# A change to a kernel

A Trainium2 kernel in raw Bass for eight cores. Each change is traced through the code before it is run; then its result is given, and at the end why.

## The inputs

From the reference program:

~~~python
D_MODEL = 1024
BATCH = 1
SEQ = 1024
DEPTH = 1
HY_WIDTH = 768
HY_ORDER = 2
HY_SHORT_CONV = 3
HY_EMB_DIM = 33
HY_FILTER_HIDDEN = 64
HY_FAST_DECAY = 0.3
HY_SLOW_DECAY = 1.5
HY_DECAY_TARGET = 1e-2
HY_MOD_SHIFT = 0.0
HEAD_DIM = 64
HEADS_PER_GROUP = 8
DILATED_GROUPS = ((128, 1), (512, 4), (2048, 16))
N_GROUPS = 3
AT_HEADS = N_GROUPS * HEADS_PER_GROUP
AT_QKV = AT_HEADS * HEAD_DIM
AT_WIDTH = HEADS_PER_GROUP * HEAD_DIM
BAND_BLOCK = 64
NORM_EPS = 1e-6
NEG_INF = -1e30
IN_COLS = 3 * HY_WIDTH + HY_WIDTH + 3 * AT_QKV + AT_WIDTH + 2 * D_MODEL
kernel_name = 'hybrid_hyena_dilated_attn_encoder_block'
_drawn_inputs = setup_inputs
def setup_inputs(seed: int = 0) -> dict:
    key = jax.random.key(seed)
    ks = jax.random.split(key, 20)
    f32 = jnp.float32
    def nrm(k, shape, scale):
        return jax.random.normal(k, shape, f32) * scale
    return {
        'x': nrm(ks[0], (BATCH, SEQ, D_MODEL), 1.0),
        'norm_g': 1.0 + nrm(ks[1], (DEPTH, D_MODEL), 0.05),
        'w_in': nrm(ks[2], (DEPTH, D_MODEL, IN_COLS), D_MODEL ** -0.5),
        'b_in': nrm(ks[3], (DEPTH, IN_COLS), 0.02),
        'conv_w': nrm(ks[4], (DEPTH, HY_SHORT_CONV, 3 * HY_WIDTH), HY_SHORT_CONV ** -0.5),
        'conv_b': nrm(ks[5], (DEPTH, 3 * HY_WIDTH), 0.02),
        'hf_w1': nrm(ks[6], (DEPTH, HY_EMB_DIM, HY_FILTER_HIDDEN), HY_EMB_DIM ** -0.5),
        'hf_b1': nrm(ks[7], (DEPTH, HY_FILTER_HIDDEN), 0.02),
        'hf_w2': nrm(ks[8], (DEPTH, HY_FILTER_HIDDEN, HY_FILTER_HIDDEN), HY_FILTER_HIDDEN ** -0.5),
        'hf_b2': nrm(ks[9], (DEPTH, HY_FILTER_HIDDEN), 0.02),
        'hf_w3': nrm(ks[10], (DEPTH, HY_FILTER_HIDDEN, HY_FILTER_HIDDEN), HY_FILTER_HIDDEN ** -0.5),
        'hf_b3': nrm(ks[11], (DEPTH, HY_FILTER_HIDDEN), 0.02),
        'hf_w4': nrm(ks[12], (DEPTH, HY_FILTER_HIDDEN, HY_ORDER * 2 * HY_WIDTH), 0.02),
        'hf_freq': 1.0 + nrm(ks[13], (DEPTH, HY_FILTER_HIDDEN), 0.05),
        'hy_skip': nrm(ks[14], (DEPTH, HY_ORDER, HY_WIDTH), 0.1),
        'q_norm_g': 1.0 + nrm(ks[15], (DEPTH, HEAD_DIM), 0.05),
        'k_norm_g': 1.0 + nrm(ks[16], (DEPTH, HEAD_DIM), 0.05),
        'w_hy_out': nrm(ks[17], (DEPTH, HY_WIDTH, D_MODEL), HY_WIDTH ** -0.5),
        'w_at_out': nrm(ks[18], (DEPTH, AT_WIDTH, D_MODEL), AT_WIDTH ** -0.5),
        'w_out': nrm(ks[19], (DEPTH, D_MODEL, D_MODEL), D_MODEL ** -0.5),
    }
def setup_inputs(seed=0):
    import zlib
    import numpy as np
    out = dict(_drawn_inputs(seed))
    spreads = {}
    factors = {'hf_b1': 4.566,
     'hf_b2': 4.061,
     'hf_b3': 3.887,
     'q_norm_g': 8.0,
     'k_norm_g': 8.0,
     'hf_freq': 2.681}
    for name, (base, spread) in spreads.items():
        noise = np.random.default_rng([zlib.crc32(name.encode()), seed]).standard_normal(out[name].shape)
        drawn = base * np.exp(spread * noise) if base else spread * noise
        out[name] = jnp.asarray(drawn.astype(out[name].dtype))
    for name, factor in factors.items():
        out[name] = (out[name] * factor).astype(out[name].dtype)
    return out
~~~

## The kernel

This version passes the check below. Parts that the changes do not touch are left out, as marked.

~~~python
from contextlib import ExitStack
import concourse.bass as bass
from concourse import mybir
F32 = mybir.dt.float32
F32R = mybir.dt.float32r
ACT = mybir.ActivationFunctionType
ALU = mybir.AluOpType
CORES = 8
P = 128
D = 1024
S = 1024
KT = D // P
# ... lines 13 to 40 left out
        self.nc, self.at, self.end = nc, start, end
# ... lines 42 to 49 left out
def sems(ctx, nc, *names):
    return [ctx.enter_context(nc.semaphore(n)) for n in names]
class Panels:
    ELEMS = 2048
    def __init__(self, ctx, nc, name, arena, sources, raw, more=None):
# ... lines 55 to 61 left out
        self.loaded = sems(ctx, nc, *[f"{name}_loaded{b}" for b in range(self.n_raw)])
        self.high_done, self.low_done = sems(ctx, nc, f"{name}_high", f"{name}_low")
# ... lines 64 to 69 left out
    def load(self, eng, u):
        b = u % self.n_raw
        if u >= self.n_raw:
            eng.wait_ge(self.low_done, u - self.n_raw + 1)
        src = self.sources[u]
        eng.dma_start(self.raw[b][:].rearrange("p (k n) -> p k n", k=src.shape[1]), src).then_inc(self.loaded[b], 16)
# ... lines 76 to 80 left out
    def low(self, dve, u):
        dve.wait_ge(self.high_done, u + 1)
        dve.tensor_tensor(self.slot(u)[:, 1, :], self.raw[u % self.n_raw][:], self.slot(u)[:, 0, :].bitcast(F32),
                          ALU.subtract).then_inc(self.low_done, 1)
# ... lines 85 to 90 left out
def normalise(nc, ps, keep, arena, io):
# ... lines 92 to 100 left out
    with ExitStack() as ctx:
        x_in = sems(ctx, nc, *[f"x_in{t}" for t in range(RING)])
        gain_in, table_in, rows_clear, rows_ready, cols_full, cols_kept = sems(
            ctx, nc, "gain_in", "table_in", "rows_clear", "rows_ready", "cols_full", "cols_kept")
        squared, mean_done, root_done, rstd_done, scaled, turned, x_high, x_low = sems(
            ctx, nc, "squared", "mean_done", "root_done", "rstd_done", "x_scaled", "x_turned", "x_high", "x_low")
        bank = lambda t: ps[:, 2 * (t % 3):2 * (t % 3) + 2, :].rearrange("p a (k n) -> p (a k) n", n=P)
        with nc.Block() as block:
# ... lines 109 to 159 left out
            def _(dve):
                def mean(t):
                    dve.wait_ge(squared, t + 1)
                    dve.tensor_scalar(stat[:, 1, t:t + 1], stat[:, 0, t:t + 1], 1.0 / D, EPS, ALU.mult, ALU.add).then_inc(mean_done, 1)
# ... lines 164 to 170 left out
                def low(t):
                    _, dst, col = tiles[t]
                    dve.wait_ge(x_high, t + 1)
                    dve.tensor_tensor(dst[1][:, :, col:col + P], bank(t), dst[0][:, :, col:col + P].bitcast(F32),
                                      ALU.subtract).then_inc(x_low, 1)
# ... lines 176 to 212 left out
def hyena_in(nc, ps, keep, arena, io, v_tok, x1_tok):
# ... lines 214 to 226 left out
    with ExitStack() as ctx:
        tok_out = sems(ctx, nc, "tok_out0", "tok_out1")
        proj_done, bank_free, z_clear, z_ready, conv_step, conv_done, turned, tok_ready, gate_ready, mul_done = sems(
            ctx, nc, "proj_done", "bank_free", "z_clear", "z_ready", "conv_step", "conv_done", "turned", "tok_ready",
            "gate_ready", "mul_done")
        mask_in, mlp_clear, mlp_in, mlp_prod, mlp_step, mlp_done = sems(
            ctx, nc, "mask_in", "mlp_clear", "mlp_in", "mlp_prod", "mlp_step", "mlp_done")
        with nc.Block() as block:
# ... lines 235 to 343 left out
            def _(dve):
                def taps(n, out, sources, count):
                    tap = [cols_p[:, n + 18 * j:n + 18 * j + 1] for j in range(3)]
                    shift = cols_p[:, ROW_CONV_B + n:ROW_CONV_B + n + 1]
                    dve.tensor_scalar(out, sources[0], tap[0], shift, ALU.mult, ALU.add).then_inc(conv_step, 1)
                    dve.wait_ge(conv_step, count + 1)
                    dve.scalar_tensor_tensor(out, sources[1], tap[1], out, ALU.mult, ALU.add).then_inc(conv_step, 1)
                    dve.wait_ge(conv_step, count + 2)
                    dve.scalar_tensor_tensor(out, sources[2], tap[2], out, ALU.mult, ALU.add).then_inc(conv_done, 1)
# ... lines 353 to 366 left out
                def mlp_layer(n):
# ... lines 368 to 375 left out
                    next_step(dve.tensor_scalar(arg_x[:], src, cols_p[:, ROW_HF + n:ROW_HF + n + 1], cols_p[:, ROW_HF + 3:ROW_HF + 4],
                                                ALU.add, ALU.mult))
                    next_step(dve.tensor_scalar(turns[:], arg_x[:], INV_2PI, ROUND, ALU.mult, ALU.add))
                    next_step(dve.tensor_scalar(turns[:], turns[:], -ROUND, None, ALU.add))
                    for part in TWO_PI:
                        next_step(dve.scalar_tensor_tensor(arg_x[:], turns[:], -part, arg_x[:], ALU.mult, ALU.add))
# ... lines 382 to 411 left out
def own_inputs(nc, ps, keep, arena, later, io):
# ... lines 413 to 443 left out
    with ExitStack() as ctx:
        [bias_in] = sems(ctx, nc, "row_bias_in")
        eps_ready, qk_full, qk_kept, sq_ready, sum_full, root_ready, recip, normed, row_full, row_kept, gate_done = sems(
            ctx, nc, "eps_ready", "qk_full", "qk_kept", "qk_sq_ready", "qk_sum_full", "qk_root_ready", "qk_recip", "qk_normed",
            "row_full", "row_kept", "gate_done")
        [half_used] = sems(ctx, nc, "half_used")
# ... lines 450 to 459 left out
        with nc.Block() as block:
# ... lines 461 to 555 left out
            def _(dve):
# ... lines 557 to 572 left out
                for job, (kind, n) in enumerate(ROW_JOBS):
# ... lines 574 to 577 left out
                    for i in range(first_row[job], first_row[job + 1]):
                        dst = val[:, i, :] if kind == "v" else gate_of(n)
                        dve.wait_ge(row_full, i + 1)
                        dve.tensor_tensor(dst, ps[:, i % 8, :], bias[:], ALU.add).then_inc(row_kept, 1)
def attention(nc, ps, keep, arena, io, fetch_next):
# ... lines 583 to 592 left out
    with ExitStack() as ctx:
        table_in = sems(ctx, nc, "alibi_in0", "alibi_in1")
        sc_full, sc_ready, neg_ready, exp_done, pt_full, pt_kept, pv_done, rden_ready, o_ready, ot_full, ot_high, ot_low = sems(
            ctx, nc, "sc_full", "sc_ready", "neg_ready", "exp_done", "pt_full", "pt_kept", "pv_done", "rden_ready", "o_ready",
            "ot_full", "ot_high", "ot_low")
        with nc.Block() as block:
# ... lines 599 to 661 left out
            def _(dve):
                def mask_scores(e):
# ... lines 664 to 667 left out
                    dve.tensor_tensor_reduce(sc[:, e % 2, :], ps[:, 2 * (e % 2):2 * (e % 2) + 2, :].rearrange("p a n -> p (a n)"),
                                             table[:, e % 2, :], 0.125, -3e38, ALU.add, ALU.max, stat[:, 0, e:e + 1]).then_inc(sc_ready, 1)
# ... lines 670 to 688 left out
                dve.tensor_tensor(o_low[:].rearrange("p a n -> p (a n)"), ps[:, 0, :], o_high[:].rearrange("p a n -> p (a n)").bitcast(F32),
                                  ALU.subtract).then_inc(ot_low, 1)
# ... lines 691 to 693 left out
class MixInputs:
    def __init__(self, ctx, nc, low, io, v_tok, x1_tok):
# ... lines 696 to 699 left out
        self.folded = low.take("filter_folded", [P, 4, 2, 2, CH])
        self.dec = low.take("decay_chunk", [P, 4, 4, CH])
        self.tapped = low.take("filter_taps", [P, 2, 2, 2, 2, CH])
# ... lines 703 to 712 left out
        self.dft_in, self.w4_in, self.dec_in, self.v_in, self.x1_in = sems(ctx, nc, "dft_in", "w4_in", "dec_in", "v_in", "x1_in")
    def load_dec(self, eng, c):
        eng.dma_start(self.dec[:].rearrange("p a b c -> p (a b c)"), self.io["decay"][c]).then_inc(self.dec_in, 16)
    def load_v(self, eng, c):
        eng.dma_start(self.v[:].rearrange("p j c -> p (j c)"), self.v_tok[c].rearrange("(a b) n -> b a n", b=8)).then_inc(self.v_in, 16)
    def load_x1(self, eng, c):
        eng.dma_start(self.x1[:].rearrange("p j c -> p (j c)"), self.x1_tok[c].rearrange("(a b) n -> b a n", b=8)).then_inc(self.x1_in, 16)
    def load_first(self, eng):
        for d in range(2):
            eng.dma_start(self.w4[64 * d:64 * d + HD], self.io["hf_w4"].rearrange("k (o d c) -> k d o c", o=2, d=2)[:, d]).then_inc(self.w4_in, 16)
        eng.dma_start(self.w4z[0:HD], self.io["w4_zero"]).then_inc(self.w4_in, 16)
        eng.dma_start(self.w4z[HD:HD + 1], self.io["hy_skip"].rearrange("a o c -> a (o c)")).then_inc(self.w4_in, 16)
        self.load_dec(eng, 0)
        eng.dma_start(self.dft[:], self.io["dft"]).then_inc(self.dft_in, 16)
        self.load_v(eng, 0)
        self.load_x1(eng, 0)
        eng.dma_start(self.inv_own1[:], self.io["inv_own1"]).then_inc(self.dft_in, 16)
        eng.dma_start(self.inv_own2[:], self.io["inv_own2"]).then_inc(self.dft_in, 16)
def mix_period(step, k):
    c, b, f, e = k, k + 1, k + 2, k + 3
    def of(n, name, *args):
        if 0 <= n < CHUNKS:
            step(name, n, *args)
    of(c, "last", 0)
    of(c, "last", 1)
    of(f, "filter", 0)
    of(c, "first", 1, 0)
    of(f, "taps", 2)
    of(f, "filter", 1)
    of(c, "first", 1, 1)
    of(f, "taps", 3)
    of(b, "second", 0, 0)
    of(f, "filter", 2)
    of(b, "second", 0, 1)
    of(f, "filter", 3)
    of(b, "inverse", 0)
    of(b, "second", 0, 2)
    of(b, "second", 0, 3)
    of(f, "first", 0, 0)
    of(f, "first", 0, 1)
    of(b, "inverse", 1)
    of(c, "second", 1, 0)
    of(e, "taps", 0)
    of(c, "second", 1, 1)
    for g in range(2):
        of(f, "spectrum", g)
    of(c, "second", 1, 2)
    for g in range(2, 4):
        of(f, "spectrum", g)
    of(c, "second", 1, 3)
    of(e, "taps", 1)
    for g in range(4, 6):
        of(f, "spectrum", g)
    of(c, "own")
    for g in range(6, 8):
        of(f, "spectrum", g)
    of(c, "own_last")
def mix_steps(step):
    step("zero", 0)
    for k in range(-3, CHUNKS):
        mix_period(step, k)
def mix_counts():
    nth, before, seen = {}, {}, {}
    def count(*step):
        before[step] = dict(seen)
        seen[step[0]] = seen.get(step[0], 0) + 1
        nth[step] = seen[step[0]]
    mix_steps(count)
    return nth, lambda name, *step: before[step].get(name, 0)
def hyena_mix(nc, ps, keep, high, mix, panels):
    h_t, x2g = keep["h_t"], keep["x2g"]
    y_high, y_low = keep["y_parts"]
    dft, inv_own1, inv_own2, spectra, ybuf, filt = mix.dft, mix.inv_own1, mix.inv_own2, mix.spectra, mix.ybuf, mix.filt
    v, x1, dec, w4, w4z, tapped, stage_f, folded = mix.v, mix.x1, mix.dec, mix.w4, mix.w4z, mix.tapped, mix.stage_f, mix.folded
    dft_in, w4_in, dec_in, v_in, x1_in = mix.dft_in, mix.w4_in, mix.dec_in, mix.v_in, mix.x1_in
    stage_d = high.take("stage_data", [P, NJ, 2, CH])
    mids = (mix.mid_a, high.take("data_mid_b", [P, NM, CH]))
    mid_t = high.take("data_mid_t", [P, NM, CH])
    back = high.take("data_back", [P, NJ, 2, CH])
    u = high.take("u_chunk", [P, NJ, CH])
    prods = high.take("products", [P, 2, 4, 2 * CH])
    own_rows = high.take("own_rows", [P, 4, P])
    y_own = high.take("y_own", [P, P])
    zero = high.take("zero_taps", [1, 2, HY])
    half = lambda t: slice(64 * t, 64 * t + 64)
    m1 = lambda j, h, t: dft[half(t), j, half(h)]
    m2 = lambda kind, c: dft[:, 8 + kind, half(c)]
    i1 = lambda kind, c, side: dft[half(side), 11 + 2 * kind + c, :]
    i2 = lambda j, h, t: dft[half(t), 15 + j, half(h)]
    QUADS = [(t, h, t if h == 0 else 1 - t) for h in range(2) for t in range(2)]
    flat = lambda ap: ap.rearrange("p a c -> p (a c)") if len(ap.shape) == 3 else ap.rearrange("p a b c -> p (a b c)")
    slots = lambda n: slice(2 * (n % 2), 2 * (n % 2) + 2)
    first_bank = lambda o, n: ((0, 2), (6, 4))[o][n]
    kept = lambda c: slice(0, 2) if c % 2 == 0 else slice(0, 3, 2)
# ... lines 807 to 814 stand in the diff
        back_in = sems(ctx, nc, *[f"back_in{j}" for j in range(NJ)])
        d_full, d_kept, x_full, prod_done, y_done, i_full, i_kept, r_full, r_used = sems(
            ctx, nc, "d_full", "d_kept", "x_full", "prod_done", "y_done", "i_full", "i_kept", "r_full", "r_used")
        own_full, own_kept, own_done, y_ready, y_high_done, y_low_done = sems(
            ctx, nc, "own_full", "own_kept", "own_done", "y_ready", "y_high_done", "y_low_done")
        def regroup_class(eng, c, o, n, classes):
            eng.wait_ge(d_kept, nth["first", c, o, n])
            if n == 0 and c:
                eng.wait_ge(x_full, nth["second", c - 1, o, 3])
            for j in range(4 * n, 4 * n + 4):
                if j in classes:
                    eng.dma_start(mids[o][class_rows(j)].rearrange("q m c -> q (m c)"), flat(stage_d[:, j:j + 1])).then_inc(sent_d[j], 16)
        def regroup_time(eng, c, classes):
            eng.wait_ge(i_kept, 2 * c + 2)
            if c:
                eng.wait_ge(r_full, 2 * c)
# ... lines 831 to 836 stand in the diff
                eng.wait_ge(k_full, 8 * c)
            eng.dma_start(filt[class_rows(j)].rearrange("q m o c -> q (m o c)"), flat(stage_f[:, j])).then_inc(sent_f[j], 16)
        with nc.Block() as block:
            @block.sync
            def _(sync):
                def taps(c, n):
                    if n == 3 and c + 1 < CHUNKS:
                        sync.wait_ge(taps_ready, 4 * c + 4)
                        mix.load_dec(sync, c + 1)
                def last(c, n):
                    if n == 1 and c + 1 < CHUNKS:
                        sync.wait_ge(r_used, 2 * c + 2)
                        mix.load_x1(sync, c + 1)
                def first(c, o, n):
                    regroup_class(sync, c, o, n, EVEN)
                    if o == 0 and n == 1 and c + 1 < CHUNKS:
                        sync.wait_ge(d_full, nth["first", c, 0, 1])
                        mix.load_v(sync, c + 1)
                def inverse(c, s):
                    if s == 1:
                        regroup_time(sync, c, EVEN)
                def filter(c, n):
                    regroup_filter(sync, c, n, 2 * n)
                def spectrum(c, g):
                    if c + 1 == CHUNKS and g == 7:
                        sync.wait_ge(k_full, 8 * CHUNKS)
                        for u in range(EARLY):
                            panels.load(sync, u)
                do = dict(taps=taps, last=last, first=first, inverse=inverse, filter=filter, spectrum=spectrum)
                mix_steps(lambda name, *a: do[name](*a) if name in do else None)
            @block.gpsimd
            def _(pool):
                def taps(c, n):
                    at = 4 * c + n
# ... lines 871 to 879 stand in the diff
                    if s == 1:
                        regroup_time(pool, c, ODD)
                def filter(c, n):
                    regroup_filter(pool, c, n, 2 * n + 1)
                do = dict(taps=taps, first=first, inverse=inverse, filter=filter)
                mix_steps(lambda name, *a: do[name](*a) if name in do else None)
            @block.tensor
            def _(pe):
                def zero_taps(c):
                    pe.wait_ge(w4_in, 16 * 4)
                    for n in range(3):
                        last = pe.matmul(ps[0:1, 4 + n, :], h_t[0:HD, 0:1], w4z[0:HD, 512 * n:512 * n + 512], start=True, stop=True)
                    last.then_inc(zero_full, 1)
                def taps(c, n):
                    at = 4 * c + n
                    if at:
                        pe.wait_ge(taps_ready, at)
                    if n == 0 and c:
                        pe.wait_ge(d_kept, nth["first", c - 1, 0, 0])
                    for j in (2 * n, 2 * n + 1):
                        for d in range(2):
                            last = pe.matmul(ps[:, d, (j % 2) * 2 * CH:(j % 2 + 1) * 2 * CH], h_t[half(d), j * P:(j + 1) * P],
                                             w4[half(d), :, c * CH:(c + 1) * CH], start=True, stop=True)
# ... lines 903 to 909 stand in the diff
                        pe.wait_ge(d_kept, nth["first", c - 1, 0, 1])
                        pe.wait_ge(k_kept, 8 * c)
                        if before("own_last", "filter", c, n):
                            pe.wait_ge(y_ready, before("own_last", "filter", c, n))
                    for j in (2 * n, 2 * n + 1):
                        for t, h, side in QUADS:
                            last = pe.matmul(ps[half(side), 2 + h, (j % 2) * 2 * CH:(j % 2 + 1) * 2 * CH], m1(j, h, t),
                                             folded[half(t), j % 4, h].rearrange("p o c -> p (o c)"), start=True, stop=True)
                    last.then_inc(f_full, 1)
                def spectrum(c, g):
                    if g == 0:
                        for j in range(NJ):
                            pe.wait_ge(sent_f[j], 16 * (c + 1))
                        pe.wait_ge(d_kept, nth["first", c, 0, 1])
                    if g >= 2:
                        pe.wait_ge(k_kept, 8 * c + g - 1)
                    for r in range(2):
                        for side in range(2):
                            last = pe.matmul(ps[half(side), 2 + g % 2, r * 2 * CH:(r + 1) * 2 * CH], m2(2 if side else int(g > 0), r),
                                             filt[:, 2 * g + side].rearrange("p o c -> p (o c)"), start=True, stop=True)
                    last.then_inc(k_full, 1)
                def first(c, o, n):
                    if o:
                        pe.wait_ge(r_used, 2 * c + n + 1)
                    elif n == 0:
                        pe.wait_ge(v_in, 16 * (c + 1))
                        pe.wait_ge(taps_ready, 4 * c + 4)
                    else:
                        pe.wait_ge(f_kept, 4 * c + 4)
                    bank = first_bank(o, n)
                    src = u if o else v
                    for j in range(4 * n, 4 * n + 4):
                        for t, h, side in QUADS:
                            last = pe.matmul(ps[half(side), bank + h, (j % 4) * CH:(j % 4 + 1) * CH], m1(j, h, t), src[half(t), j, :],
                                             start=True, stop=True)
                    last.then_inc(d_full, 1)
                def second(c, o, g):
                    at = nth["second", c, o, g]
                    if g == 0:
                        for j in range(NJ):
                            pe.wait_ge(sent_d[j], 16 * ((nth["first", c, o, 1]) // 2))
                        if o == 0 and c:
                            pe.wait_ge(d_kept, nth["first", c - 1, 1, 1])
                        elif o == 0:
                            pe.wait_ge(zero_ready, 1)
                    if at > 2:
                        pe.wait_ge(prod_done, at - 2)
                    for r in range(2):
                        for side in range(2):
                            out = ps[half(side), 4 + g % 2, r * 2 * CH:(r + 1) * 2 * CH]
                            if g or side:
                                last = pe.matmul(out, m2(2 if side else 1, r), mids[o][:, 4 * g + side:4 * g + side + 3:2, :], start=True, stop=True)
                            else:
                                pe.matmul(out[:, 0:CH], m2(0, r), mids[o][:, 0, :], start=True, stop=True)
                                last = pe.matmul(out[:, CH:2 * CH], m2(1, r), mids[o][:, 2, :], start=True, stop=True)
                    last.then_inc(x_full, 1)
                def inverse(c, s):
                    pe.wait_ge(y_done, y_count(nth["second", c, 0, 2 * s + 1]))
                    if s:
                        pe.wait_ge(i_kept, 2 * c + s)
                    elif c:
                        pe.wait_ge(d_kept, nth["first", c - 1, 1, 0])
                    for r in range(2):
                        for side in range(2):
                            y = ybuf[half(side), 2 * s:2 * s + 2, r, :]
                            out = ps[:, 6 + side, :]
                            if s or side:
                                last = pe.matmul(out, i1(1, r, side), y, start=(r == 0), stop=(r == 1), skip_group_check=True)
                            else:
                                pe.matmul(out[:, 0:CH], i1(0, r, side), y[:, 0, 0:CH], start=(r == 0), stop=(r == 1), skip_group_check=True)
                                pe.matmul(out[:, CH:2 * CH], i1(1, r, side), y[:, 0, CH:2 * CH], start=False, stop=(r == 1), skip_group_check=True)
                                pe.matmul(out[:, 2 * CH:4 * CH], i1(1, r, side), y[:, 1, :], start=False, stop=(r == 1), skip_group_check=True)
                    last.then_inc(i_full, 1)
                def last_product(c, n):
                    bank = (6, 4)[n]
                    if n == 0 and c:
                        pe.wait_ge(own_kept, c)
                    if n == 0:
                        pe.wait_ge(i_kept, before("inverse", "last", c, n))
                    else:
# ... lines 990 to 1003 left out
                    else:
                        pe.wait_ge(d_kept, nth["first", c, 1, 0])
                    for r in range(2):
                        for g in range(4):
                            for side in range(2):
                                out = ps[32 * g:32 * g + 32, 6 + side, 0:2 * CH]
                                y = ybuf[half(side), g, r, :]
                                if g or side:
                                    last = pe.matmul(out, inv_own1[half(side), 2 + r, :], y, start=(r == 0), stop=(r == 1), skip_group_check=True)
                                else:
                                    pe.matmul(out[:, 0:CH], inv_own1[half(0), r, :], y[:, 0:CH], start=(r == 0), stop=(r == 1), skip_group_check=True)
                                    pe.matmul(out[:, CH:2 * CH], inv_own1[half(0), 2 + r, :], y[:, CH:2 * CH], start=False, stop=(r == 1),
                                              skip_group_check=True)
                    last.then_inc(own_full, 1)
                def own_last(c):
                    pe.wait_ge(own_kept, c + 1)
                    pe.wait_ge(k_kept, before("spectrum", "own_last", c))
                    if c:
                        pe.wait_ge(y_ready, c)
                    for b in range(4):
                        last = pe.matmul(ps[:, 2, 0:P], own_rows[:, b, :], inv_own2[:, b, :], start=(b == 0), stop=(b == 3))
                    last.then_inc(own_done, 1)
                do = dict(zero=zero_taps, taps=taps, filter=filter, spectrum=spectrum, first=first, second=second, inverse=inverse,
                          last=last_product, own=own, own_last=own_last)
                pe.wait_ge(dft_in, 16 * 3)
                mix_steps(lambda name, *a: do[name](*a) if name in do else None)
            @block.scalar
            def _(act):
                def filter(c, n):
                    at = 4 * c + n
                    act.wait_ge(f_full, at + 1)
                    if c:
                        for j in (2 * n, 2 * n + 1):
                            act.wait_ge(sent_f[j], 16 * c)
                    act.activation(stage_f[:, 2 * n:2 * n + 2].rearrange("p j h o c -> p h j (o c)"),
                                   ps[:, 2:4, :].rearrange("p h (j n) -> p h j n", j=2), ACT.Copy).then_inc(f_kept, 1)
                def spectrum(c, g):
                    act.wait_ge(k_full, 8 * c + g + 1)
                    if c and g == 0:
                        act.wait_ge(prod_done, nth["second", c - 1, 0, 3])
                    if c >= 2:
                        act.wait_ge(prod_done, nth["second", c - 2, 1, g // 2])
                    act.activation(spectra[:, kept(c), g // 2, :, (g % 2) * CH:(g % 2 + 1) * CH].rearrange("p o r c -> p r o c"),
                                   ps[:, 2 + g % 2, :].rearrange("p (r o c) -> p r o c", r=2, o=2), ACT.Copy).then_inc(k_kept, 1)
                def first(c, o, n):
                    at = nth["first", c, o, n]
                    act.wait_ge(d_full, at)
                    if at > 2:
                        for j in range(4 * n, 4 * n + 4):
                            act.wait_ge(sent_d[j], 16 * ((at - 1) // 2))
                    act.activation(stage_d[:, 4 * n:4 * n + 4].rearrange("p j h c -> p h j c"),
                                   ps[:, first_bank(o, n):first_bank(o, n) + 2, :].rearrange("p h (j c) -> p h j c", j=4), ACT.Copy).then_inc(d_kept, 1)
                def inverse(c, s):
                    act.wait_ge(i_full, 2 * c + s + 1)
                    if s == 0 and c:
                        for j in range(NJ):
                            act.wait_ge(back_in[j], 16 * c)
                    act.activation(mid_t[:, 8 * s:8 * s + 8].rearrange("p (m h) c -> p h m c", h=2),
                                   ps[:, 6:8, :].rearrange("p h (m c) -> p h m c", m=4), ACT.Copy).then_inc(i_kept, 1)
                def own(c):
                    act.wait_ge(own_full, c + 1)
                    if c:
                        act.wait_ge(own_done, c)
                    act.activation(own_rows[:].rearrange("p (h a) n -> p h (a n)", h=2), ps[:, 6:8, 0:2 * CH], ACT.Copy).then_inc(own_kept, 1)
                def own_last(c):
                    act.wait_ge(y_ready, c + 1)
                    act.activation(y_high[:, c, :], y_own[:], ACT.Copy).then_inc(y_high_done, 1)
                    if c + 2 == CHUNKS:
                        panels.high(act, 0)
                do = dict(filter=filter, spectrum=spectrum, first=first, inverse=inverse, own=own, own_last=own_last)
                mix_steps(lambda name, *a: do[name](*a) if name in do else None)
            @block.vector
            def _(dve):
                def zero_taps(c):
                    dve.wait_ge(zero_full, 1)
                    dve.tensor_tensor(zero[0:1].rearrange("p o c -> p (o c)"), ps[0:1, 4:7, :].rearrange("p a n -> p (a n)"),
                                      w4z[HD:HD + 1], ALU.add).then_inc(zero_ready, 1)
                def taps(c, n):
                    at = 4 * c + n
                    if n == 0:
# ... lines 1084 to 1090 stand in the diff
                    if n:
                        op.then_inc(taps_ready, 1)
                    else:
                        op.then_inc(row_cleared, 1)
                        dve.wait_ge(row_cleared, c + 1)
# ... lines 1096 to 1101 stand in the diff
                    dve.wait_ge(x_full, at)
                    if g == 0:
                        dve.wait_ge(k_kept, 8 * c + 8)
                    if at > 2:
                        dve.wait_ge(y_done, y_count(at - 2))
                    prod = prods[:, at % 2]
                    dve.tensor_tensor(prod.rearrange("p (x k) n -> p x k n", x=2),
                                      ps[:, 4 + g % 2, :].rearrange("p (x n) -> p x n", x=2).unsqueeze(2).to_broadcast([P, 2, 2, 2 * CH]),
                                      spec.unsqueeze(1).to_broadcast([P, 2, 2, 2 * CH]), ALU.mult).then_inc(prod_done, 1)
                    dve.wait_ge(prod_done, at)
                    if g == 0 and before("own", "second", c, o, g):
                        dve.wait_ge(own_full, before("own", "second", c, o, g))
                    if before("inverse", "second", c, o, 0):
                        dve.wait_ge(i_full, before("inverse", "second", c, o, 0))
                    dve.tensor_tensor(ybuf[:, g, 0], prod[:, 0], prod[:, 3], ALU.subtract).then_inc(y_done, 1)
                    dve.tensor_tensor(ybuf[:, g, 1], prod[:, 1], prod[:, 2], ALU.add).then_inc(y_done, 1)
                    if g == 0:
                        dve.wait_ge(y_done, y_count(at) - 1)
                        dve.tensor_copy(ybuf[0:1, 0, :, 0:CH], prod[0:1, 0:4:3, 0:CH]).then_inc(y_done, 1)
                def last_product(c, n):
                    if n == 0:
                        dve.wait_ge(x1_in, 16 * (c + 1))
                        if c:
                            dve.wait_ge(d_full, nth["first", c - 1, 1, 1])
                    dve.wait_ge(r_full, 2 * c + n + 1)
                    pairs = lambda ap: ap[:, 4 * n:4 * n + 4, :].rearrange("p (a b) c -> p b a c", b=2)
                    bank = (6, 4)[n]
                    dve.tensor_tensor(pairs(u), ps[:, bank:bank + 2, 0:2 * CH].rearrange("p b (a c) -> p b a c", a=2), pairs(x1),
                                      ALU.mult).then_inc(r_used, 1)
                def own_last(c):
                    dve.wait_ge(own_done, c + 1)
                    if c:
                        dve.wait_ge(y_low_done, c)
                    dve.tensor_tensor(y_own[:], ps[:, 2, 0:P], x2g[:, c, :], ALU.mult).then_inc(y_ready, 1)
                    dve.wait_ge(y_high_done, c + 1)
                    dve.tensor_tensor(y_low[:, c, :], y_own[:], y_high[:, c, :].bitcast(F32), ALU.subtract).then_inc(y_low_done, 1)
                    if c + 2 == CHUNKS:
                        panels.low(dve, 0)
                do = dict(zero=zero_taps, taps=taps, second=second, last=last_product, own_last=own_last)
                mix_steps(lambda name, *a: do[name](*a) if name in do else None)
EARLY = 4
def out_panels(w_at, w_hy, w_out):
    return [columns(w, 0, D, k, k + 2) for w in (w_at, w_hy, w_out) for k in range(0, w.shape[0] // P, 2)]
def merge(nc, ps, keep, panels, arena, io, out):
    ident, mix = keep["sq"][:, 0, :], keep["mix"]
    m_high, m_low = [arena.take(f"merged_{n}", [P, KT, P], F32R) for n in ("high", "low")]
    parts = {"at": keep["o_parts"], "hy": keep["y_parts"], "out": (m_high, m_low)}
    merged = arena.take("merged", [P, D])
    branch = arena.take("branch", [P, D])
    x_own = arena.take("x_own", [P, D])
    N_U = len(panels.sources)
    jobs = [("at", 0, PAIRS // 2), ("hy", PAIRS // 2, HYT // 2), ("out", PAIRS // 2 + HYT // 2, KT // 2)]
    with ExitStack() as ctx:
        x_in, product_done, panel_used, at_gated, hy_gated, merged_ready, turned, m_high_done, m_low_done, o_ready, stored = sems(
            ctx, nc, "x_own_in", "up_done", "up_panel_used", "at_gated", "hy_gated", "merged_ready", "m_turned", "m_high_done",
            "m_low_done", "o_ready", "stored")
        with nc.Block() as block:
            @block.sync
            def _(sync):
                for u in range(EARLY, N_U):
                    panels.load(sync, u)
                sync.dma_start(x_own[:], io["x_ext"][OWN:OWN + P, :]).then_inc(x_in, 16)
                sync.wait_ge(o_ready, 1)
                sync.dma_start(out, x_own[:]).then_inc(stored, 16)
                sync.wait_ge(stored, 16)
            @block.tensor
            def _(pe):
                for n, (name, first, count) in enumerate(jobs):
                    if name == "out":
                        pe.wait_ge(merged_ready, 1)
                        for k in range(KT):
                            last = pe.transpose(ps[:, 6 + k // 4, (k % 4) * P:(k % 4 + 1) * P], merged[:, k * P:(k + 1) * P], ident)
                        last.then_inc(turned, 1)
                        pe.wait_ge(m_low_done, 1)
                    for i in range(count):
                        pe.wait_ge(panels.low_done, first + i + 1)
                        for kk in range(2):
                            for wp, xp in SPLIT:
                                for h in range(2):
                                    last = pe.matmul(ps[:, 2 * n + h, :], parts[name][xp][:, 2 * i + kk, :],
# ... lines 1182 to 1195 left out
            def _(dve):
# ... lines 1197 to 1207 left out
                dve.tensor_tensor(merged[:], merged[:], branch[:], ALU.add).then_inc(merged_ready, 1)
                panels.low(dve, jobs[2][1] + 1)
                dve.wait_ge(m_high_done, 1)
                dve.tensor_tensor(m_low[:].rearrange("p k n -> p (k n)"), ps[:, 6:8, :].rearrange("p a n -> p (a n)"),
                                  m_high[:].rearrange("p k n -> p (k n)").bitcast(F32), ALU.subtract).then_inc(m_low_done, 1)
# ... lines 1213 to 1216 left out
                dve.tensor_tensor(x_own[:], bank(2), x_own[:], ALU.add).then_inc(o_ready, 1)
def program(nc, io, out):
# ... lines 1219 to 1222 left out
    with ExitStack() as ctx:
        ps = ctx.enter_context(nc.psum_tensor("psum", [P, 8, 512], F32))
# ... lines 1225 to 1236 left out
        keep["panels"] = Panels(ctx, nc, "win", main, in_panels(io["w_in"]), 2, Arena(nc, end_in, end))
        after = main.at
# ... lines 1239 to 1251 left out
        mix = MixInputs(ctx, nc, low, io, v_tok, x1_tok)
# ... lines 1253 to 1255 left out
        panels = Panels(ctx, nc, "wout", last, sources, len(sources) - 1)
# ... lines 1257 to 1396 left out
~~~

## The check

Each version is built for the chip and then run in the instruction-level simulator with its race detector on. The run must end, and the outputs must be finite and agree with the reference within bounds. A version can fail by a data race, a semaphore race, a deadlock, NaN or inf, wrong values, a read of memory that it has not written, or a refusal by the build. The simulator fills memory that was never written with NaN and refuses most reads of bytes that still belong to an earlier tile. The race detector takes semaphore waits and drains, with what follows from them, as order. Queue order serves between TensorE's matmuls and transposes, except in the row-tile case below; on another engine it does not order a compute instruction's write after an earlier compute instruction's read, whatever the distance. It also counts as data races, when nothing orders them, two engines on one PSUM bank and 32-partition quadrant, reads included; two matmuls from different row tiles of one tiling mode into one bank and quadrant; and two Pool instructions in which different Q7 cores both read or both write the same 16 partitions, the cores being counted from each operand's start partition. A wait on an engine's compute instruction covers its earlier compute instructions. Most reads of SBUF or PSUM bytes last written under another tensor's name are refused, padding included.

## Change 1, to the kernel above

~~~diff
--- before.py
+++ after.py
@@ -807,8 +807,8 @@
     nth, before = mix_counts()
     y_count = lambda i: 2 * i + (i + 3) // 4
     with ExitStack() as ctx:
-        zero_full, zero_ready, taps_full, row_cleared, taps_ready, folded_ready, f_full, f_kept, k_full, k_kept = sems(
-            ctx, nc, "zero_full", "zero_ready", "taps_full", "row_cleared", "taps_ready", "folded_ready", "f_full", "f_kept", "k_full",
+        zero_full, zero_ready, taps_full, row_cleared, taps_ready, sum_ready, diff_ready, f_full, f_kept, k_full, k_kept = sems(
+            ctx, nc, "zero_full", "zero_ready", "taps_full", "row_cleared", "taps_ready", "sum_ready", "diff_ready", "f_full", "f_kept", "k_full",
             "k_kept")
         sent_f = sems(ctx, nc, *[f"sent_f{j}" for j in range(NJ)])
         sent_d = sems(ctx, nc, *[f"sent_d{j}" for j in range(NJ)])
@@ -831,6 +831,9 @@
             for j in range(NJ):
                 if j in classes:
                     eng.dma_start(flat(back[:, j:j + 1]), mid_t[class_rows(j)].rearrange("q m c -> q (m c)")).then_inc(back_in[j], 16)
+        def fold(eng, n, h, op, ready):
+            eng.tensor_tensor(folded[:, slots(n), h].rearrange("p j o c -> p j (o c)"), tapped[:, n % 2, 0].rearrange("p j o c -> p j (o c)"),
+                              tapped[:, n % 2, 1].rearrange("p j o c -> p j (o c)"), op).then_inc(ready, 1)
         def regroup_filter(eng, c, n, j):
             eng.wait_ge(f_kept, 4 * c + n + 1)
             if n == 0 and c:
@@ -871,9 +874,7 @@
                     pool.wait_ge(taps_ready, at + 1)
                     if at >= 2:
                         pool.wait_ge(f_full, at - 1)
-                    for h, op in ((0, ALU.add), (1, ALU.subtract)):
-                        pool.tensor_tensor(folded[:, slots(n), h].rearrange("p j o c -> p j (o c)"), tapped[:, n % 2, 0].rearrange("p j o c -> p j (o c)"),
-                                           tapped[:, n % 2, 1].rearrange("p j o c -> p j (o c)"), op).then_inc(folded_ready, 1)
+                    fold(pool, n, 0, ALU.add, sum_ready)
                 def first(c, o, n):
                     regroup_class(pool, c, o, n, ODD)
                 def inverse(c, s):
@@ -903,7 +904,8 @@
                     last.then_inc(taps_full, 1)
                 def filter(c, n):
                     at = 4 * c + n
-                    pe.wait_ge(folded_ready, 2 * at + 2)
+                    pe.wait_ge(sum_ready, at + 1)
+                    pe.wait_ge(diff_ready, at + 1)
                     if at:
                         pe.wait_ge(f_kept, at)
                     if n == 0 and c:
@@ -1084,7 +1086,8 @@
                         dve.wait_ge(dec_in, 16 * (c + 1))
                     dve.wait_ge(taps_full, at + 1)
                     if at >= 2:
-                        dve.wait_ge(folded_ready, 2 * at - 2)
+                        dve.wait_ge(sum_ready, at - 1)
+                        dve.wait_ge(diff_ready, at - 1)
                     t = tapped[:, n % 2]
                     op = dve.tensor_tensor(t.rearrange("p d j o c -> p (d j) o c"), ps[:, 0:2, :].rearrange("p d (j o c) -> p (d j) o c", j=2, o=2),
                                            dec[:, n].unsqueeze(2).to_broadcast([P, 4, 2, CH]), ALU.mult)
@@ -1096,6 +1099,10 @@
                         if c == 0:
                             dve.wait_ge(zero_ready, 1)
                         dve.tensor_copy(t[0:1, 0, 0], zero[0:1, :, c * CH:(c + 1) * CH]).then_inc(taps_ready, 1)
+                    dve.wait_ge(taps_ready, at + 1)
+                    if at >= 2:
+                        dve.wait_ge(f_full, at - 1)
+                    fold(dve, n, 1, ALU.subtract, diff_ready)
                 def second(c, o, g):
                     at = nth["second", c, o, g]
                     spec = spectra[:, (1 + c % 2) if o else 0, g]
~~~

### Trace

1. The hunks, in order.
- Semaphores: `folded_ready` is replaced by `sum_ready` and `diff_ready`. Eleven targets and eleven strings.
- New helper `fold(eng, n, h, op, ready)`: reads `tapped[:, n % 2, 0]` and `[..., 1]`, writes `folded[:, slots(n), h]`, adds 1 to `ready`.
- Pool `taps`: the loop over two halves becomes one `fold` with h = 0, ADD, on `sum_ready`.
- PE `filter`: `folded_ready >= 2*at+2` becomes two waits for `at + 1`.
- DVE `taps`, before the product: `folded_ready >= 2*at-2` becomes two waits for `at - 1`.
- DVE `taps`, at the end: waits on `taps_ready` and `f_full`, then `fold` with h = 1, SUBTRACT, on `diff_ready`.

2. Do names and shapes hold? The list reads zero_full, zero_ready, taps_full, row_cleared, taps_ready, sum_ready, diff_ready, f_full, f_kept, k_full, k_kept on both sides, in the same order. `fold` uses `folded`, `tapped` and `slots`, all bound above it. `folded[:, slots(n), h]` on [P, 4, 2, 2, CH] gives [P, 2, 2, CH], regrouped to [P, 2, 2*CH]; `tapped[:, n % 2, 0]` on [P, 2, 2, 2, 2, CH] gives the same. The expression is the removed one, with `eng` for `pool`. One extra semaphore: this function holds about fifty against the 256 on the core, of which some are reserved. Lines 990 to 1003 are left out; they belong to PE's last product and own steps, and nothing printed still names `folded_ready`.

3. Is the new operand set legal on VectorE? Two SBUF inputs, SBUF output, full 128 partitions, all starting at partition 0. `folded` and `tapped` are taken without a dtype, just as before, and no PSUM is touched. The Trainium skill's VectorE page warns of a hang when two SBUF inputs start in different quadrants. Here both start in quadrant 0, so `fold` is not such an instruction.

4. Does the DVE fold read finished taps? For n = 1, 2, 3 the product carries `op.then_inc(taps_ready, 1)`. For n = 0 the product increments `row_cleared`, that is waited for, and then the copy of row 0 increments `taps_ready`. Counts: at = 0 gives 1, at = 1 gives 2, at = 4 gives 5. The fold follows `dve.wait_ge(taps_ready, at + 1)`, which stands outside the `else`, so it applies to every n. The same-engine read after write, which the skill says the DRAIN emitted after every DVE op does not make safe, therefore has a semaphore. Only DVE increments `taps_ready`, so no other increment can meet the wait.

5. Could the DVE product overwrite `tapped` while a fold still reads it? The product at `at` writes slot n % 2, last read by both folds of `at - 2`. Now the waits are `sum_ready >= at - 1` and `diff_ready >= at - 1`. At at = 2, each must be 1, meaning fold 0 on Pool and fold 0 on DVE are complete. At at = 5, each must be 4: folds 0 to 3. At the last, at = 4*CHUNKS-1, folds through at - 2. Queue order on DVE would not serve for its own earlier read, but the `diff_ready` wait does. Slot parity carries across chunks because four is even: n = 0 of chunk 1 (at = 4) uses slot 0, last used at at = 2.

6. Could either fold overwrite `folded` while PE reads it? Filter n reads `folded[half(t), j % 4, h]` for j = 2n, 2n+1: slots 0,1 for even n, and 2,3 for odd. These match `slots(n)`. The previous reader is filter `at - 2`, whose last matmul raises `f_full` to `at - 1`. DVE waits for that under `if at >= 2`, and Pool keeps its own wait. The earlier DVE write of that half is also ordered, through `diff_ready`, PE and `f_full`. For at = 0 and 1 no earlier reader exists.

7. Do Pool and DVE collide now that they run side by side? They write h = 0 and h = 1, which are disjoint bytes of each j row, and both only read `tapped`. Shared SBUF ports make one engine block, by the SBUF page; that costs time, not order. The two Pool folds that once ran back to back are now one per step, working on each core's own partitions.

8. Does PE see both halves? Filter `at` needs `sum_ready >= at + 1` and `diff_ready >= at + 1`. Each has a single producing engine that adds one per taps step, so filter 0 needs 1 and 1, and filter 7 needs 8 and 8. The old 2*at+2 counted the same two results. First writes of both halves precede the first filter read.

9. Can the new DVE wait on `f_full` close a cycle? Step order: period k = -3 runs taps(0,0) and taps(0,1), with no `f_full` wait. Period -2 runs filter(0,0), taps(0,2), filter(0,1), taps(0,3), filter(0,2), filter(0,3), and later taps(1,0), taps(1,1). The needs:
- at = 2: `f_full >= 1`, filter 0, earlier.
- at = 3: `f_full >= 2`, filter 1, earlier.
- at = 4: `f_full >= 3`, filter 2, earlier.
- at = 5: `f_full >= 4`, filter 3, earlier.

The pattern repeats for each chunk.

10. What do those filters wait on in turn? Filter(c,0) needs `d_kept` for first(c-1,0,1), `k_kept >= 8*c` and `y_ready` counted by `before`. first(c-1,0,1) and the eight spectrum steps lie in the previous period, and `before` counts only earlier steps. Filters also need `f_kept >= at`, from the previous filter on ACT, which for c > 0 needs `sent_f` of chunk c - 1. Those DMAs are issued in the earlier filter steps by sync and Pool. Every engine walks the same `mix_steps` sequence, so each wait points backward. Within a taps step the order is PE product, DVE scaling, then the folds; PE does not wait on a fold there. No cycle appears.

11. Do removed waits leave something uncovered? PSUM banks 0 and 1 are still released by `taps_ready`, raised before the fold. `load_dec` for c + 1 waits on `taps_ready >= 4*c+4`, and the fold does not read `dec`. The DMAs from `stage_f` do not depend on the fold semaphores.

12. Weighing: no fault was found. The riskiest new access is the DVE write of `folded[:, slots(n), 1]` over bytes PE reads, closed by `dve.wait_ge(f_full, at - 1)`; next is the product overwriting `tapped`, closed by `dve.wait_ge(diff_ready, at - 1)`. The forecast is a pass, the small remainder being left-out lines.

Verdict before the run: it passes the check (chance of passing: 95 in 100).

### Result

The version passed the check. It also gave the right result on a Trainium2 chip.

## Why change 1 passed

A near version failed with a semaphore race:

~~~text
SemaphoreRace: DVE (I-7331) increments semaphore 190:folded_ready from 2 to 3 and is not ordered after PE (I-4923)'s wait for it >= 2, which can be met by Pool (I-4667) (incremented it to 2) and also by this update: on hardware the wait may pass after either.
~~~

From that version to this one:

~~~diff
--- before.py
+++ after.py
@@ -808,6 +808,6 @@
     y_count = lambda i: 2 * i + (i + 3) // 4
     with ExitStack() as ctx:
-        zero_full, zero_ready, taps_full, row_cleared, taps_ready, folded_ready, f_full, f_kept, k_full, k_kept = sems(
-            ctx, nc, "zero_full", "zero_ready", "taps_full", "row_cleared", "taps_ready", "folded_ready", "f_full", "f_kept", "k_full",
+        zero_full, zero_ready, taps_full, row_cleared, taps_ready, sum_ready, diff_ready, f_full, f_kept, k_full, k_kept = sems(
+            ctx, nc, "zero_full", "zero_ready", "taps_full", "row_cleared", "taps_ready", "sum_ready", "diff_ready", "f_full", "f_kept", "k_full",
             "k_kept")
         sent_f = sems(ctx, nc, *[f"sent_f{j}" for j in range(NJ)])
@@ -832,7 +832,7 @@
                 if j in classes:
                     eng.dma_start(flat(back[:, j:j + 1]), mid_t[class_rows(j)].rearrange("q m c -> q (m c)")).then_inc(back_in[j], 16)
-        def fold(eng, n, h, op):
+        def fold(eng, n, h, op, ready):
             eng.tensor_tensor(folded[:, slots(n), h].rearrange("p j o c -> p j (o c)"), tapped[:, n % 2, 0].rearrange("p j o c -> p j (o c)"),
-                              tapped[:, n % 2, 1].rearrange("p j o c -> p j (o c)"), op).then_inc(folded_ready, 1)
+                              tapped[:, n % 2, 1].rearrange("p j o c -> p j (o c)"), op).then_inc(ready, 1)
         def regroup_filter(eng, c, n, j):
             eng.wait_ge(f_kept, 4 * c + n + 1)
@@ -875,5 +875,5 @@
                     if at >= 2:
                         pool.wait_ge(f_full, at - 1)
-                    fold(pool, n, 0, ALU.add)
+                    fold(pool, n, 0, ALU.add, sum_ready)
                 def first(c, o, n):
                     regroup_class(pool, c, o, n, ODD)
@@ -905,5 +905,6 @@
                 def filter(c, n):
                     at = 4 * c + n
-                    pe.wait_ge(folded_ready, 2 * at + 2)
+                    pe.wait_ge(sum_ready, at + 1)
+                    pe.wait_ge(diff_ready, at + 1)
                     if at:
                         pe.wait_ge(f_kept, at)
@@ -1086,5 +1087,6 @@
                     dve.wait_ge(taps_full, at + 1)
                     if at >= 2:
-                        dve.wait_ge(folded_ready, 2 * at - 2)
+                        dve.wait_ge(sum_ready, at - 1)
+                        dve.wait_ge(diff_ready, at - 1)
                     t = tapped[:, n % 2]
                     op = dve.tensor_tensor(t.rearrange("p d j o c -> p (d j) o c"), ps[:, 0:2, :].rearrange("p d (j o c) -> p (d j) o c", j=2, o=2),
@@ -1101,5 +1103,5 @@
                     if at >= 2:
                         dve.wait_ge(f_full, at - 1)
-                    fold(dve, n, 1, ALU.subtract)
+                    fold(dve, n, 1, ALU.subtract, diff_ready)
                 def second(c, o, g):
                     at = nth["second", c, o, g]
~~~

It could most easily have broken where two engines now report the halves of `folded` to PE. PE's filter reads both halves, and the code keeps this right with `pe.wait_ge(sum_ready, at + 1)` and `pe.wait_ge(diff_ready, at + 1)`. Pool alone raises the first and DVE alone the second, so each count names particular folds.

The near version let both engines raise `folded_ready`. Its first filter waited for `2 * at + 2` = 2, meaning one Pool fold and one DVE fold. DVE's folds 0 and 1 could make that 2 while Pool's fold 0 was unfinished: the `f_full` wait starts only at `at >= 2`, and nothing makes DVE's fold 1 wait for Pool. The message shows this: PE's wait for 2 can be met by Pool (I-4667) and also by DVE (I-7331). I-7331 is the fold of step 1: Pool's fold 1 waits for DVE's product 1, which follows DVE's fold 0, so the first two increments were the two folds of step 0.

The rule comes from the message: a wait must not be satisfiable by different, unordered increments. Before the change, Pool raised the semaphore alone. The second half also has `dve.wait_ge(f_full, at - 1)` and the waits before the product, which protect `folded` and `tapped` from reuse.

The trace in hindsight. Step 8 decided it: each semaphore has "a single producing engine that adds one per taps step", so filter 0 needs 1 and 1 and filter 7 needs 8 and 8. Step 5 names the folds that each of the product's waits stands for. Neither names a shared count as the danger; step 12 ranks the write of `folded` first. Step 2 noted lines 990 to 1003 as left out, and `regroup_filter` and `regroup_class` call `class_rows`, which is not printed; the pass settles that nothing there breaks the check, and the chip run gave the right result. The near version on a chip: not run.

To carry over. When work that raised one semaphore from one engine is split over two engines, check that no wait on it can be met by one engine running ahead; a semaphore per producer closes that.
